# A change to a kernel

A Trainium2 kernel in raw Bass. Each change is traced through the code before it is run; then its result is given, and at the end why.

## The inputs

From the reference program:

~~~python
D_MODEL = 1024
BATCH = 1
SEQ = 512
DEPTH = 1
DEC_BATCH = 1
DEC_SEQ = 1024
PAST_LEN = 128
ATT_HEADS = 4
ATT_QK_DIM = 64
ATT_V_DIM = 2 * ATT_QK_DIM
ATT_WIDTH = ATT_HEADS * ATT_V_DIM
Q_BLOCK = 128
HG_HEADS = 4
HG_K = 128
HG_V = 128
HG_WIDTH = HG_HEADS * HG_V
HG_CHUNK = 64
MIX_WIDTH = ATT_WIDTH + HG_WIDTH
IN_SPLITS = (ATT_HEADS * 2 * ATT_QK_DIM, ATT_HEADS * 2 * ATT_QK_DIM, ATT_WIDTH,
             HG_HEADS * HG_K, HG_HEADS * HG_K, HG_HEADS * HG_K, HG_WIDTH, HG_WIDTH)
IN_WIDTH = sum(IN_SPLITS)
N_EXPERTS = 16
EC_CAPACITY = 2
EXPERT_FF = 1024
EPS = 1e-6
kernel_name = 'hybrid_diffattn_hgrn2_ec_encoder'
_drawn_inputs = setup_inputs
def setup_inputs(seed: int = 0) -> dict:
    key = jax.random.key(seed)
    ks = jax.random.split(key, 20)
    nrm = jax.random.normal
    f32 = jnp.float32
    return {
        'x_prompt': nrm(ks[0], (BATCH, SEQ, D_MODEL), f32),
        'x_sample': nrm(ks[1], (DEC_BATCH, DEC_SEQ, D_MODEL), f32),
        'norm_mix_g': 1.0 + 0.02 * nrm(ks[2], (DEPTH, D_MODEL), f32),
        'w_in': nrm(ks[3], (DEPTH, D_MODEL, IN_WIDTH), f32) * D_MODEL ** -0.5,
        'lambda_q1': 0.1 * nrm(ks[4], (DEPTH, ATT_QK_DIM), f32),
        'lambda_k1': 0.1 * nrm(ks[5], (DEPTH, ATT_QK_DIM), f32),
        'lambda_q2': 0.1 * nrm(ks[6], (DEPTH, ATT_QK_DIM), f32),
        'lambda_k2': 0.1 * nrm(ks[7], (DEPTH, ATT_QK_DIM), f32),
        'diff_subln_g': 1.0 + 0.02 * nrm(ks[8], (DEPTH, ATT_V_DIM), f32),
        'hgrn_lb': 0.5 * nrm(ks[9], (DEPTH, 2, HG_HEADS * HG_K), f32),
        'hgrn_norm_g': 1.0 + 0.02 * nrm(ks[10], (DEPTH, HG_V), f32),
        'w_out': nrm(ks[11], (DEPTH, MIX_WIDTH, D_MODEL), f32) * MIX_WIDTH ** -0.5,
        'norm_ffn_g': 1.0 + 0.02 * nrm(ks[12], (DEPTH, D_MODEL), f32),
        'w_router': nrm(ks[13], (DEPTH, D_MODEL, N_EXPERTS), f32) * D_MODEL ** -0.5,
        'w_gate': nrm(ks[14], (DEPTH, N_EXPERTS, D_MODEL, EXPERT_FF), f32) * D_MODEL ** -0.5,
        'w_up': nrm(ks[15], (DEPTH, N_EXPERTS, D_MODEL, EXPERT_FF), f32) * D_MODEL ** -0.5,
        'w_down': nrm(ks[16], (DEPTH, N_EXPERTS, EXPERT_FF, D_MODEL), f32) * EXPERT_FF ** -0.5,
        'final_norm_g': 1.0 + 0.02 * nrm(ks[17], (D_MODEL,), f32),
    }
def setup_inputs(seed=0):
    import zlib
    import numpy as np
    out = dict(_drawn_inputs(seed))
    spreads = {}
    factors = {'lambda_k1': 3.092,
     'lambda_q2': 3.058,
     'diff_subln_g': 4.29,
     'hgrn_norm_g': 4.728,
     'norm_ffn_g': 4.133,
     'final_norm_g': 2.872}
    for name, (base, spread) in spreads.items():
        noise = np.random.default_rng([zlib.crc32(name.encode()), seed]).standard_normal(out[name].shape)
        drawn = base * np.exp(spread * noise) if base else spread * noise
        out[name] = __import__('jax').numpy.asarray(drawn.astype(out[name].dtype))
    for name, factor in factors.items():
        out[name] = (out[name] * factor).astype(out[name].dtype)
    return out
~~~

## The kernel

This version passes the check below. Parts that the changes do not touch are left out, as marked.

~~~python
import itertools
from contextlib import ExitStack, contextmanager
from dataclasses import dataclass
import numpy as np
import concourse.bass as bass
from concourse import mybir
F32 = mybir.dt.float32
F32R = mybir.dt.float32r
I32 = mybir.dt.int32
U32 = mybir.dt.uint32
ALU = mybir.AluOpType
ACT = mybir.ActivationFunctionType
# ... lines 13 to 15 left out
DT = D // P
# ... lines 17 to 25 left out
EXPERTS = 16
FF = 1024
FT = FF // P
# ... lines 29 to 33 left out
GROUPS = [0, 32, 64]
HALF_S, HALF_P = T_SAMPLE // 2, T_PROMPT // 2
LAST, FIRST = slice(0, CAP_PROMPT), slice(CAP_PROMPT, 2 * CAP_PROMPT)
CHOICE_ROWS = 80
BIG = 3.0e38
def level_masks():
# ... lines 40 to 43 left out
    for k in range(1, 6):
        half = 1 << (k - 1)
# ... lines 46 to 55 left out
        self.sem, self.end = sem, 0
class Signal:
    def __init__(self, line, per, ahead=True, times=HEADS):
        self.sem, self.per = line.sem, per
# ... lines 60 to 62 left out
    def at(self, i, k):
        return i * self.per + (self.start + k + 1)
# ... lines 65 to 90 left out
def keep_clock(pe, bank, ident, count):
    for _ in range(count):
        pe.matmul(bank[:, 0:P], ident[:], ident[:], start=True, stop=True)
class Rounds:
    def __init__(self, sem, table, table_last, shares, index):
        self.sem, self.shares, self.index = sem, shares, index
# ... lines 97 to 102 left out
        self.steps = [(*group, what) for group in paired + joint + last for what in range(3)]
# ... lines 104 to 121 left out
def build(nc, x_s, x_p, g_mix, w_in, lq1, lk1, lq2, lk2, subln, lb_cols, hg_norm, w_out, g_ffn,
# ... lines 123 to 126 left out
    with ExitStack() as whole:
        keep = lambda name, shape, dt=F32: whole.enter_context(nc.sbuf_tensor(name, shape, dt))
        psum = whole.enter_context(nc.psum_tensor("psum", [P, 8 * BLK], F32))
        banks = [psum[:, b * BLK:(b + 1) * BLK] for b in range(8)]
        ident = keep("ident", [P, P])
        aff, aff_last = keep("aff", [CHOICE_ROWS, T_SAMPLE // 2]), keep("aff_last", [CHOICE_ROWS, HALF_P])
        shares, index = keep("shares", [CHOICE_ROWS, P]), keep("index", [CHOICE_ROWS, P], U32)
# ... lines 134 to 140 left out
class Constants:
    def __init__(self, nc, ctx, sem, ident, minus_half, aff, shares, ins):
        keep = lambda name, shape: ctx.enter_context(nc.sbuf_tensor(name, shape, F32))
        self.ins, self.ident, self.minus_half, self.aff, self.shares = ins, ident, minus_half, aff, shares
# ... lines 145 to 156 left out
    def load_ident(self, sp):
        sp.dma_start(self.ident[:], self.ins["ident"]).then_inc(self.ident_in, 16)
# ... lines 159 to 215 left out
def overlay(nc, ctx, size, layouts):
# ... lines 217 to 220 left out
    ctx.enter_context(nc.sbuf_tensor(f"held_{next(iter(layouts[0]))}", [P, size // 4], F32))
# ... lines 222 to 277 left out
        m.gate, m.at = of[f"gate{end}"], of[f"at{end}"]
# ... lines 279 to 291 left out
def normalise(sem, g, T, x, g_mix, consts, tiles, mem, before=None, turned_dram=None):
# ... lines 293 to 308 left out
        def body(step):
            kind, t = step
            if kind == "turn":
                if g == 0 and t == 0:
                    pe.wait_ge(consts.ident_in, 16)
                pe.wait_ge(scaled.sem, scaled.at(0, t))
                for b in range(2):
                    if t >= len(tiles):
                        read = hi_done if before else lo_done
                        pe.wait_ge(read.sem, read.at(0, 2 * (t - len(tiles)) + b))
                    elif before:
                        pe.wait_ge(before.signals["lo_done"].sem, before.signals["lo_done"].last(0))
                    for n in range(4):
                        mm = pe.transpose(bank(t, b)[:, n * P:(n + 1) * P],
                                          mem.h[t % H][:, (4 * b + n) * P:(4 * b + n + 1) * P], consts.ident[:])
                    mm.then_inc(turned.sem, 1)
        return body
    def scalar(act):
        def body(step):
            kind, t = step
            if kind == "square":
                act.wait_ge(x_in[t].sem, x_in[t].last(0))
                if t:
                    act.wait_ge(squared.sem, squared.at(0, t - 1))
                act.activation(mem.junk[:], mem.xt[t][:], ACT.Square, accum_out=ss[:, t:t + 1]).then_inc(squared.sem, 1)
            elif kind == "split" and before:
                if t >= 2:
                    act.wait_ge(stored[t % 2], 16 * (t // 2))
                for b in range(2):
                    act.wait_ge(turned.sem, turned.at(0, 2 * t + b))
                    act.copy(mem.turned[t % 2][:, 4 * b:4 * b + 4, :], chunked(bank(t, b))).then_inc(hi_done.sem, 1)
                act.wait_ge(hi_done.sem, hi_done.at(0, 2 * t + 1))
                act.dma_start(turned_dram.rearrange("(n p) c -> p n c", p=P)[:, :, t * P:(t + 1) * P],
                              mem.turned[t % 2]).then_inc(stored[t % 2], 16)
            elif kind == "split":
                for b in range(2):
                    act.wait_ge(turned.sem, turned.at(0, 2 * t + b))
                    act.copy(mem.hT_hi[:, 4 * b:4 * b + 4, t * P:(t + 1) * P], chunked(bank(t, b))).then_inc(hi_done.sem, 1)
        return body
    def vector(dve):
        def body(step):
            kind, t = step
            if kind == "square":
                dve.wait_ge(squared.sem, squared.at(0, t))
                dve.tensor_scalar(ms[:, t:t + 1], ss[:, t:t + 1], 1.0 / D, EPS, ALU.mult, ALU.add).then_inc(summed.sem, 1)
            elif kind == "scale":
                if t == 0:
                    dve.wait_ge(g_in.sem, g_in.last(0))
                dve.wait_ge(powed.sem, powed.at(0, t))
                if t >= H:
                    dve.wait_ge(turned.sem, turned.at(0, 2 * (t - H) + 1))
                dve.scalar_tensor_tensor(mem.h[t % H][:], mem.xt[t][:], rstd[:, t:t + 1], mem.g_row[:],
                                         ALU.mult, ALU.mult).then_inc(scaled.sem, 1)
            elif kind == "split" and not before:
                for b in range(2):
                    dve.wait_ge(hi_done.sem, hi_done.at(0, 2 * t + b))
                    part = (slice(None), slice(4 * b, 4 * b + 4), slice(t * P, (t + 1) * P))
                    dve.tensor_tensor(mem.hT_lo[part], chunked(bank(t, b)), mem.hT_hi[part].bitcast(F32),
                                      ALU.subtract).then_inc(lo_done.sem, 1)
        return body
    def gpsimd(pool):
        def body(step):
            kind, t = step
            if kind == "square":
                pool.wait_ge(summed.sem, summed.at(0, t))
                pool.tensor_tensor(rstd[:, t:t + 1], ms[:, t:t + 1], consts.minus_half[:, 0:1], ALU.pow).then_inc(powed.sem, 1)
# ... lines 375 to 388 left out
        def body(step):
            q = step[1]
            act.wait_ge(loaded[q], 16)
            if 2 * q >= HALF:
                act.wait_ge(summed.sem, summed.last(HEADS - 1))
            act.copy(half_of(0, q), of(mem.hT_raw, q)).then_inc(hi_done.sem, 1)
        return body
    def vector(dve):
        def body(step):
            q = step[1]
            dve.wait_ge(hi_done.sem, hi_done.at(0, q))
            dve.tensor_tensor(half_of(1, q), of(mem.hT_raw, q), half_of(0, q).bitcast(F32),
                              ALU.subtract).then_inc(lo_done.sem, 1)
# ... lines 402 to 405 left out
class Projection:
    def __init__(self, sem, T, cols, ring, by_dve, banks, w_in, mem, before=None, rows=None):
        self.by_block = before is None
        self.cols, self.ring, self.mem, self.banks, self.before, self.rows = cols, ring, mem, banks, before, rows
        self.w = w_in.rearrange("(n p) c -> p n c", p=P)
        self.NB = T // BLK
# ... lines 412 to 420 left out
        for k in range(2):
            uses = []
            for t in range(len(cols)):
                for b in range(self.NB):
                    if self.bank_of(t, b) == k:
                        if t in by_dve:
                            uses.append(((t, b), self.land_dve, by_dve.index(t) * self.NB + b))
# ... lines 428 to 432 left out
    def load(self, sp, j, column, u):
        part = self.w[:, (u % 2) * HALF:(u % 2 + 1) * HALF, self.cols[u // 2]:self.cols[u // 2] + BLK]
        src = part[:, :, 0:P] if column is None else part[:, :, P:][:, :, bass.ds(column, P)]
        if self.before and column is None and u < self.ring:
# ... lines 437 to 443 left out
    def split_hi(self, act, j, u, first):
        if self.before and first and u < 2:
# ... lines 446 to 450 left out
        if self.by_block and first and u == 2:
# ... lines 452 to 458 left out
    def multiply(self, pe, j, u, b, part, first):
        tile, half = divmod(u, 2)
# ... lines 461 to 464 left out
        if self.rows and first and not self.by_block and (u, b, part) == (1, 0, 0):
            pe.wait_ge(self.rows.sem, self.rows.last(0))
        if half == 0 and part == 0:
            bank = self.bank_of(tile, b)
            if self.before and first and self.uses[bank].uses[0][0] == (tile, b):
                pe.wait_ge(*self.before.uses[bank].before(HEADS, self.before.uses[bank].uses[0][0]))
            if self.rows and first and u == 0:
# ... lines 472 to 478 left out
        for n in range(part * HALF // CUTS, (part + 1) * HALF // CUTS):
            k = half * HALF + n
# ... lines 481 to 486 left out
    def piece(self, n):
        u, b, part = n // (CUTS * self.NB), n // CUTS % self.NB, n % CUTS
        steps = [("unit", u, b, part)]
        if b == 0 and part == 0 and u + 1 < self.units:
            steps.insert(0, ("split", u + 1))
        if b == self.NB - 1 and part == CUTS - 1 and u % 2:
            steps.append(("land", u // 2))
        return steps
def weight(step, NB):
    return 0 if step[0] in ("squares", "mean") else 2 if step[0] != "level" else NB + 2 if NB == 2 else 3
def beside(slots, proj, lead=0):
    pieces = CUTS * proj.units * proj.NB
    out, done, passed = [("split", 0)], 0, 0
    counted = lambda step: weight(step, proj.NB)
    total = sum(map(counted, slots))
    for step in slots:
# ... lines 503 to 509 left out
def beside_at(slots, proj):
    out = [("split", 0)]
    for step in slots:
# ... lines 513 to 523 left out
    for step in host:
# ... lines 525 to 530 left out
def turning(NT, pairs):
    out = [("square", 0), ("square", 1)]
    for t in range(NT + pairs - 1):
        if t < NT:
            out += [("scale", t), ("turn", t)]
        if t + 2 < NT:
            out.append(("square", t + 2))
        if t >= pairs - 1:
            out.append(("split", t - pairs + 1))
    return out
def mix(nc, ctx, x_s, x_p, g_mix, w_in, lq1, lk1, lq2, lk2, subln, lb_cols, hg_norm, w_out, g_ffn, w_router,
        masks_in, dist_in, ident_in, ident, minus_half, psum, banks, aff, aff_last, shares, index, index_cols, gate_cols, h2_dram, y_dram, turned_dram):
    sem = ctx.enter_context(semaphores(nc, "m"))
    consts = Constants(nc, ctx, sem, ident, minus_half, aff, shares,
                       {"ident": ident_in, "lq1": lq1, "lk1": lk1, "lq2": lq2, "lk2": lk2, "lb_cols": lb_cols,
# ... lines 546 to 555 left out
    o = project_out(sem, (x_s, x_p), w_out, g_ffn, w_router, consts, banks, mem_o, aff, aff_last, shares, index, index_cols, gate_cols, h2_dram, y_dram, u_p.signals["lo_done"], h_p, a_p)
    o_early, o_beside, o_tiles = o.stages
    into_attention = lambda step: weight(step[1], 2) if step[0] == "h" else 0
    joined = []
    for h, a in ((h_s, a_s), (h_p, a_p)):
        pieces = [("a", step) for step in a.stages[0] if step[0] != "take"]
# ... lines 562 to 567 stand in the diff
        joined[1][at:at] = [("o", s) for s in of]
    any_of_a = lambda step: step[0] == "a"
    unpacked = [("u", step) for step in u_p.stages[0]]
    at_step = {("scores", 0, 0): [("h", ("split", 0))], ("weigh", 0): unpacked[2:3], ("exp", 1, 1): unpacked[3:4]}
    in_lone = {("norm", 1): [step for _, step in unpacked[0:2]]}
    crossing = []
    for step in a_s.stages[3]:
# ... lines 575 to 578 left out
        elif step[1] not in (0, 11):
            crossing += [("h", s) for n in range(CUTS) for s in h_p.proj.piece(CUTS * (step[1] - 1) + n)]
        crossing += at_step.get(step, ())
    at_tile = {("split", 2): [("split", 0)], ("split", 3): [("split", 1)], ("turn", 5): [("unit", 0, 0, 0)],
               ("turn", 6): [("unit", 0, 0, 1)], ("turn", 7): [("unit", 1, 0, 0)], ("split", 7): [("unit", 1, 0, 1)]}
    first_tiles = [s for step in turning(T_SAMPLE // P, 2)
                   for s in [("n", step), *(("h", of) for of in at_tile.get(step, ()))]]
    begun = [("unit", 0, 1, 0), ("unit", 0, 1, 1), ("split", 2), ("unit", 1, 1, 0), ("unit", 1, 1, 1)]
    done = [of for steps in at_tile.values() for of in steps] + begun
# ... lines 588 to 592 left out
    for step in a_p.stages[3]:
        if step[0] not in ("pieces", "piece"):
            ending.append(("a", step))
        ending += [("o", s) for s in o_beside.get(step, ())]
    def program(eng, bodies, tile, made):
        n, h, a, (unpacked,) = bodies
        def heads(body, steps, units, then=None, lone_steps={}, other=tile):
            for lone in (False, True):
                with ExitStack() as loop:
                    i = HEADS - 2 if lone else loop.enter_context(eng.Fori(0, HEADS - 2))
                    for step in steps:
                        if step != ("split", 0):
# ... lines 605 to 608 left out
                        if step == ("unit", units - 1, 0, 0):
                            if not lone:
                                body(("split", 0), i, i + 2)
                            elif then:
                                then(("split", 0), None, 0)
        for kind, step in first_tiles:
# ... lines 615 to 619 left out
        for kind, step in opening:
            if kind == "h":
                h[0](step, None, 0)
                if step == ("unit", h_s.proj.units - 1, 0, 0):
                    h[0](("split", 0), 0, 1)
            else:
                n[1](step)
        for g, (hs, ats) in enumerate(((h_s, a_s), (h_p, a_p))):
            heads(h[g], hs.stages[1], hs.proj.units, a[g], in_heads if g else {})
            for kind, step in joined[g]:
                if kind == "h":
                    h[g](step, HEADS - 1, None)
                elif kind == "a" and step != ("split", 0):
# ... lines 633 to 635 left out
                if kind == "a" and step == ("unit", ats.proj.units - 1, 0, 0):
                    a[g](("split", 0), 0, 1)
            heads(a[g], ats.stages[1], ats.proj.units, None, {} if g else in_lone, unpacked)
            if g == 0:
                for kind, step in crossing:
# ... lines 641 to 644 left out
                    else:
                        h[1](step, None, 0)
                        if step == ("unit", h_p.proj.units - 1, 0, 0):
                            h[1](("split", 0), 0, 1)
        for kind, step in ending:
# ... lines 650 to 653 left out
        for step in o_tiles:
# ... lines 655 to 694 left out
def hgrn(sem, g, T, w_in, masks_in, consts, banks, mem, after, rows):
    plain, sem = sem, lambda name: plain(f"h_{name}")
    NT, NB = T // P, T // BLK
    ident, lb, one_minus_lb, hg_g, carried, minus_half = (
        consts.ident, consts.lb, consts.one_minus_lb, consts.hg_g, consts.carried, consts.minus_half)
    X, FAR, TURN = banks[0:4], banks[4], banks[5]
    V, Q, FF_, FB, G = range(5)
    proj = Projection(sem, T, [COL_HI, COL_HQ, COL_HFF, COL_HFB, COL_HG], 5, [Q, G], banks[6:8], w_in, mem,
# ... lines 703 to 746 left out
        for step in slots:
# ... lines 748 to 775 left out
        at = T // 2 - (T >> (k - 1))
# ... lines 777 to 893 left out
    def scalar(act):
        start_signals(act, [proj.hi, proj.land_act, q_taken, v_rows, far_placed, k_rows, squared])
        taken = {V: v_turned, Q: q_taken, FF_: gates, FB: gates, G: gate_taken}
        def body(step, i, j):
# ... lines 898 to 910 left out
            elif kind == "start":
# ... lines 912 to 914 left out
                for d in range(2):
                    act.copy(mem.q[d][:, 0:T], mem.land[Q][:, 0:T]).then_inc(q_taken.sem, 1)
# ... lines 917 to 948 left out
    def vector(dve):
# ... lines 950 to 953 left out
        def level(d, k, i):
# ... lines 955 to 958 left out
            half = 1 << (k - 1)
# ... lines 960 to 1071 left out
        def body(step, i, j):
            kind = step[0]
            if kind == "start":
                all_mixed(pool)
                pool.wait_ge(o_summed.sem, o_summed.last(i - 1))
                for d in range(2):
                    pool.wait_ge(gates.sem, gates.at(i, d))
                    carry()
                    pool.tensor_scalar(mem.k[d][:, 0:T], mem.f1[d][:, 0:T], -1.0, 1.0, ALU.mult,
                                       ALU.add).then_inc(k_made.sem, 1)
                pool.wait_ge(squared.sem, squared.last(i - 1))
                decays(i, range(1, 2))
                pool.wait_ge(proj.land_dve.sem, proj.land_dve.at(i, 2 * NB - 1))
                pool.wait_ge(mixed.sem, mixed.last(i - 1))
                carry()
                pool.tensor_copy(mem.gate[:, 0:T], mem.land[G][:, 0:T]).then_inc(gate_taken.sem, 1)
            elif kind == "level" and step[1] == 1:
                decays(i, range(2, 8))
            elif kind == "diag":
                pool.wait_ge(summed_up.sem, summed_up.last(i))
                pool.wait_ge(gate_taken.sem, gate_taken.at(i, 0))
                of = mem.masked[0][:, 0:NT * 32].rearrange("p (w t) -> p w t", t=32)
                for n, z in enumerate(range(0, P, 32)):
                    pool.wait_ge(placed.sem, placed.at(i, n - 1))
                    carry(slice(z, z + 32))
                    pool.tensor_copy(mem.at[z:z + 32, 0:NT, z:z + 32], of[z:z + 32, :, :]).then_inc(placed.sem, 1)
            elif kind == "mean":
                b = step[1]
                pool.wait_ge(placed.sem, placed.last(i))
                pool.wait_ge(mean.sem, mean.at(i, b))
                pool.wait_ge(normed.sem, normed.at(i, b - NB))
                cols = slice(BC * b, BC * (b + 1))
                pool.tensor_tensor(rstd[:, cols], ms[:, cols], minus_half[:, 0:BC], ALU.pow).then_inc(powed.sem, 1)
# ... lines 1105 to 1108 left out
def attention(sem, g, T, w_in, dist_in, consts, banks, mem, before):
    plain, sem = sem, lambda name: plain(f"a_{name}")
    NT, NB = T // P, T // BLK
    ident, slope_cols, neg_lam, att_g, carried, minus_half = (
        consts.ident, consts.slope_cols, consts.neg_lam, consts.att_g, consts.carried, consts.minus_half)
    TURN, OUT = banks[4], banks[5]
    Q, K, V = range(3)
    proj = Projection(sem, T, [COL_AQ, COL_AK, COL_AV], 3, [], banks[6:8], w_in, mem, before.proj)
    dist_ready = sem("dist_ready").sem
# ... lines 1118 to 1140 left out
    for t in range(NT + 1):
# ... lines 1142 to 1160 left out
        if turned_out:
            slots += [("piece", CUTS * (t + 1)), ("mix", t // BC - 1)]
        if 0 < t < NT:
            slots.append(("weigh", t))
        if t == NT - 1:
            slots.append(("take", 0))
# ... lines 1167 to 1170 left out
        elif NB == 2:
            slots += [("take", 1), ("pieces", NT + 1)]
# ... lines 1173 to 1177 left out
    if NB == 1:
        slots.append(("take", 1))
    slots += [("pieces", n) for n in range(NT + NB, last)] + [("mix", NB - 1)]
    alone = [s for s in slots if s[0] not in ("pieces", "piece", "take")]
    first = [("pieces", n) for n in range(last)]
    first[4 * NB:4 * NB] = [("take", 0), ("take", 1)]
    first = beside_at(first, proj)
    stages = first, beside_at(slots, proj), alone, [s for s in slots if s[0] != "take"]
    def score_banks(t, j):
        return banks[2 * j:2 * j + 2] if NB == 2 else [banks[2 * j + t % 2]]
    def apart(step):
        return step[0] == "turn" and step[2] == 1 and (step[1] >= NT - 2 or step[1] == 0)
    def bank_of(step):
        if step in (("v_rows", 1), ("turn", 0, 1)):
# ... lines 1192 to 1194 left out
    for step in slots:
        if step[0] == "v_rows" and step[1] == 0:
            turn_uses.append((step, v_rows, step[1]))
        if step[0] == "turn" and not apart(step):
            turn_uses.append((step, w_rows, NB * step[1] + step[2]))
        if step[0] == "mix":
# ... lines 1201 to 1214 left out
    def loads(sp, behind_first=None):
# ... lines 1216 to 1222 left out
        sp.dma_start(mem.dist[:], dist_in).then_inc(dist_ready, 16)
# ... lines 1224 to 1227 left out
    def tensor(pe):
        start_signals(pe, [proj.summed, v_turned, scored, w_turned, summed, o_turned])
        def body(step, i, j):
            kind = step[0]
            if kind == "unit":
                proj.multiply(pe, j, *step[1:], i is None)
            elif kind == "v_rows":
# ... lines 1235 to 1240 left out
                for n in range(BC):
                    at = b * BLK + n * P
                    mm = pe.transpose(bank_of(step)[:, n * P:(n + 1) * P], mem.land[V][:, at:at + P], ident[:])
# ... lines 1244 to 1253 left out
            elif kind == "turn":
# ... lines 1255 to 1264 left out
                for n in range(BC):
                    at = b * BLK + n * P
                    mm = pe.transpose(bank_of(step)[:, n * P:(n + 1) * P], weights[t % 2][:, at:at + P], ident[:])
# ... lines 1268 to 1278 left out
            elif kind == "mix":
# ... lines 1280 to 1282 left out
                for n in range(BC):
                    mm = pe.transpose(TURN[:, n * P:(n + 1) * P], mem.normed[:, n, :], ident[:])
                mm.then_inc(o_turned.sem, 1)
        return body
    def scalar(act):
        start_signals(act, [proj.hi, proj.land_act, k_first, q_first, v_rows, exped, w_rows, squared])
        def body(step, i, j):
            kind = step[0]
            if kind == "split":
                proj.split_hi(act, j, step[1], i is None)
            elif kind == "land":
                n = step[1]
                if i is None:
                    held = before.signals[{Q: "v_turned", K: "q_taken", V: "gates"}[n]]
# ... lines 1297 to 1307 left out
                act.wait_ge(v_turned.sem, v_turned.at(i, b))
                act.wait_ge(summed.sem, summed.last(i - 1))
                act.copy(mem.v[:, b * BC:(b + 1) * BC, :], chunked(bank_of(step))).then_inc(v_rows.sem, 1)
            elif kind == "take":
                m = step[1]
                if m == 0:
                    act.wait_ge(proj.land_act.sem, proj.land_act.at(j, NB * K + NB - 1))
                    if i is None:
                        for held in (before.signals[name] for name in ("mixed", "o_summed", "gates", "gate_taken")):
                            act.wait_ge(held.sem, held.last(HEADS - 1))
                    act.wait_ge(scored.sem, scored.last(j - 1))
                    for of in range(2):
                        act.copy(k_both[of][rows_of(of), 0:T], mem.land[K][rows_of(of), 0:T]).then_inc(k_first.sem, 1)
                for half in range(2):
                    high = act.activation(q_hi[m][rows_of(half), 0:T], mem.land[Q][rows_of(m), 0:T], ACT.Copy,
# ... lines 1323 to 1331 left out
            elif kind == "turn":
# ... lines 1333 to 1345 left out
    def vector(dve):
        carry = Carrier(dve, carried[0], minus_half)
        start_signals(dve, [proj.lo, slopes, taken, biased, ratio, weighed, scales, rescaled, normed, mixed])
        def body(step, i, j):
            kind = step[0]
            if kind == "split":
                proj.split_lo(dve, j, step[1])
            elif kind == "take":
                dve.wait_ge(dist_ready, 16 * (g + 1))
                if i is None:
                    dve.wait_ge(before.signals["squared"].sem, before.signals["squared"].last(HEADS - 1))
                m = step[1]
                dve.wait_ge(scored.sem, scored.last(j - 1))
                if m == 0:
                    for of in range(2):
                        dve.wait_ge(k_first.sem, k_first.at(j, of))
                        made = dve.tensor_tensor(k_both[of][rows_of(1 - of), 0:T], mem.land[K][rows_of(of), 0:T],
                                                k_both[of][rows_of(of), 0:T].bitcast(F32), ALU.subtract)
                dve.wait_ge(q_first.sem, q_first.at(j, m))
                for half in range(2):
                    made = dve.scalar_tensor_tensor(q_lo[m][rows_of(half), 0:T], mem.land[Q][rows_of(m), 0:T],
# ... lines 1367 to 1421 left out
            elif kind == "mix":
# ... lines 1423 to 1429 left out
        def body(step, i, j):
            kind = step[0]
            if kind == "mean":
                b = step[1]
                pool.wait_ge(scales.sem, scales.at(i, 4 * b + 3))
                pool.wait_ge(normed.sem, normed.at(i, b - 1))
                pool.tensor_tensor(rstd[:, 0:BC], ms[:, 8:8 + BC], minus_half[:, 0:BC], ALU.pow).then_inc(powed.sem, 1)
# ... lines 1437 to 1440 left out
def project_out(sem, xs, w_out, g_ffn, w_router, consts, banks, mem, aff, aff_last, shares, index, index_cols, gate_cols, h2_dram, y_dram, rows, before_h, before):
    NT = N_TOK // P
    ident, minus_half = consts.ident, consts.minus_half
# ... lines 1444 to 1453 left out
    chosen = Rounds(plain("chosen"), aff, aff_last, shares, index)
# ... lines 1455 to 1461 left out
    def mixed_half(u):
        tile, half = u // 2, 1 - u % 2
        return mem.mixT[tile][:, half * HALF:(half + 1) * HALF, :]
    one, two, three = (slice(first, first + EXPERTS) for first in GROUPS)
# ... lines 1466 to 1472 left out
    def rows_of(t):
        group, at = divmod(t, BC)
        first = GROUPS[group]
        if t >= NT - 2:
            at -= 2
            return aff_last[first:first + EXPERTS, at * P:(at + 1) * P]
        return aff[first:first + EXPERTS, at * P:(at + 1) * P]
# ... lines 1480 to 1485 left out
    beside = {("exp", 0, 1): [("split", 0)], ("weigh", 0): [("split", 1)], ("pieces", 1): [("sum", 0, 0)],
              ("pieces", 2): [("sum", 0, 1)], ("weigh", 1): [("weights", 4), ("weights", 5)], ("pieces", 3): [("sum", 0, 2)],
              ("weigh", 2): [("weights", 6), ("weights", 7)], ("turn", 2, 0): [("sum", 0, 3)],
              ("weigh", 3): [("split", 2), ("split", 3)], ("out", 2): [("sum", 1, 0)], ("piece", 9): [("sum", 1, 1)],
# ... lines 1490 to 1496 left out
    for t in range(NT + 2):
        behind, ahead = (BEHIND.get(n, (0,) * 5) for n in (t, t - 1))
        if t + 1 < NT:
            tiles.append(("split", 2 * t + 2))
        if t < NT:
            tiles.append(("sum", t, 0))
        if t == 2:
            tiles.append(("turn", 0))
# ... lines 1505 to 1508 left out
        if 1 < t <= NT:
            tiles.append(("turn", t - 1))
# ... lines 1511 to 1523 left out
            tiles.append(("split", 2 * t + 3))
# ... lines 1525 to 1532 left out
    def late_loads(sp):
        for held in (before.signals["taken"], before.signals["v_turned"]):
            sp.wait_ge(held.sem, held.last(HEADS - 1))
        for n in range(HALF, DT):
            earlier = slot[:n].count(slot[n])
            if earlier:
                sp.wait_ge(w_lo, n - slot[:n][::-1].index(slot[n]))
# ... lines 1540 to 1558 left out
    def tensor(pe):
        def body(step):
# ... lines 1561 to 1605 left out
            elif kind == "place":
# ... lines 1607 to 1609 left out
                pe.transpose(TURNED[0:EXPERTS, 0:P], a_row, ident[:]).then_inc(shares_turned, 1)
# ... lines 1611 to 1613 left out
            elif kind == "merge":
# ... lines 1615 to 1621 left out
                for n, of in enumerate((index_f, best)):
                    mm = pe.transpose(SUMS[t][n][:, 0:EXPERTS], of[rows, :], ident[rows, rows])
                mm.then_inc(columns_turned, 1)
        return body
    def scalar(act):
        def body(step):
            kind, t = step[0:2]
            if kind == "split":
# ... lines 1630 to 1649 left out
            elif kind == "turn":
# ... lines 1651 to 1675 left out
    def gpsimd(pool):
        def body(step):
            kind, t = step[0:2]
            if kind == "mean":
                pool.wait_ge(mean, t + 1)
                pool.tensor_tensor(rstd[:, t:t + 1], ms[:, t:t + 1], minus_half[:, 0:1], ALU.pow).then_inc(powed, 1)
            elif kind == "back":
                pool.wait_ge(chosen.sem, chosen.ends[1])
                pool.tensor_copy(back_index[one, :], index[two, 0:P][:, ::-1]).then_inc(backed, 1)
                pool.tensor_copy(index_f[one, :], index[one, 0:P]).then_inc(backed, 1)
                pool.tensor_copy(index_f[three, low], index[three, FIRST]).then_inc(backed, 1)
            elif kind == "merge" and t == 0:
                at, _, _, _, ((to, _),) = lists[0]
                pool.wait_ge(merged_s, 2)
                pool.tensor_tensor(apart[at], apart[at], later[at], ALU.mult).then_inc(moved_s, 1)
                pool.wait_ge(moved_s, 1)
                pool.tensor_tensor(index_f[to], index_f[at], apart[at], ALU.add).then_inc(moved_s, 1)
            elif kind == "split":
                u = t
                pool.wait_ge(m_hi, u + 1)
                pool.tensor_tensor(mem.w_lo[:, u % 2, :, :], mixed_half(u),
                                  mem.w_hi[:, u % 2, :, :].bitcast(F32), ALU.subtract).then_inc(m_lo, 1)
        return body
    def vector(dve):
        def body(step):
# ... lines 1701 to 1742 left out
            elif kind == "merge" and t == 0:
                dve.wait_ge(backed, 4)
                at, first, second, before, ((to, _),) = lists[0]
                dve.tensor_tensor(later[at], second, first, ALU.is_gt).then_inc(merged_s, 1)
                dve.scalar_tensor_tensor(apart[at], back_index[at], float(before), index_f[at], ALU.add,
                                         ALU.subtract).then_inc(merged_s, 1)
                dve.tensor_tensor(best[to], first, second, ALU.max).then_inc(merged_s, 1)
            elif kind == "merge" and t == 1:
                dve.wait_ge(chosen.sem, chosen.ends[2])
                dve.tensor_copy(back_index[three, low], index[three, LAST][:, ::-1]).then_inc(merged_p, 1)
                at, first, second, before, results = lists[1]
                dve.tensor_tensor(later[at], second, first, ALU.is_gt).then_inc(merged_p, 1)
# ... lines 1755 to 1757 left out
                for to in results:
                    dve.tensor_tensor(best[to], first, second, ALU.max).then_inc(merged_p, 1)
# ... lines 1760 to 1773 left out
    return Heads(None, (early, beside, tiles), (early_loads, late_loads), tensor, scalar, vector, gpsimd, {})
def experts(nc, ctx, w_gate, w_up, w_down, g_final, ident, minus_half, psum, banks, index_cols, gate_cols, h2_dram, y_dram, out_p, out_s):
    RAW, PARTS, PAIRS, UNITS = 8, 4, EXPERTS // 2, 3 * DT
# ... lines 1777 to 1782 stand in the diff
    with ExitStack() as c:
        sem = c.enter_context(semaphores(nc, "e"))
        sb = lambda name, shape, dt=F32: c.enter_context(nc.sbuf_tensor(name, shape, dt))
        raw = sb("raw", [P, RAW, FF])
        w_hi, w_lo = sb("we_hi", [P, PARTS, FF], F32R), sb("we_lo", [P, PARTS, FF], F32R)
# ... lines 1788 to 1821 left out
        x_hi_made, x_lo_made = Signal(sem("x_hi_made"), 2 * 4), Signal(sem("x_lo_made"), 2 * 4)
# ... lines 1823 to 1835 left out
        def half(p, stage):
            first = (p + {"gate": 0, "up": 1, "down": 0, "turn": 1}[stage]) % 2
            return banks[4 * first:4 * first + 4]
        def pair_of_banks(p, stage, b):
            first = 4 * ((p + {"gate": 0, "up": 1}[stage]) % 2) + 2 * b
            both = psum[:, first * BLK:(first + 2) * BLK].rearrange("p (n c) -> p n c", c=BLK)
# ... lines 1842 to 1844 left out
        def pair_steps(i, late, last):
            out = []
            after = {Q - 1: ("gate", 0), Q: ("silu", 0), 2 * Q - 1: ("up", 0), 2 * Q: ("high", 0), 2 * Q + 1: ("low", 0),
                     3 * Q - 1: ("gate", 1), 3 * Q: ("silu", 1), 4 * Q - 1: ("up", 1), 4 * Q: ("high", 1), 4 * Q + 1: ("low", 1)}
            for p in range(2):
                for n in range(UNITS):
                    ahead = n + PARTS - 1
                    if ahead < UNITS:
                        out.append(("split", i, p, ahead))
                    elif not (last and p == 1):
                        out.append(("split", *next_of(i, p), ahead - UNITS))
                    out.append(("unit", i, p, n))
                    if n in after:
                        out.append((after[n][0], i, p, after[n][1]))
                    if n == 4 * Q + 2 and not (last and p == 1):
                        out.append(("turn", *next_of(i, p)))
                    if late:
                        u = (2 * i + p - FIRST_LATE) * UNITS + n
                        out += [(kind, i, p, q) for later, kind in enumerate(("square", "mean", "norm")) for q in beside(u, later)]
                out.append(("last" if last and p == 1 else "result", i, p))
# ... lines 1865 to 1873 stand in the diff
                    body(*step)
            for i in range(LOOPED, PAIRS):
                for step in pair_steps(i, True, i == PAIRS - 1):
# ... lines 1877 to 1883 left out
        with nc.Block() as block:
            @block.sync
            def _(sp):
# ... lines 1887 to 1900 left out
                    sp.dma_start(to, y[:, s, :]).then_inc(y_out[s], 16)
                def loads(i, late):
                    for p in range(2):
# ... lines 1904 to 1910 stand in the diff
                                w, h = (w_gate, w_up)[n // Q % 2], n // (2 * Q)
                                at = (n % Q) * 2 * P
                                src = w[0, bass.ds(e, 1), at:at + 2 * P, h * BLK:(h + 1) * BLK].rearrange("e (a p) f -> p (e a) f", p=P)
                                to = raw[:, s, :].rearrange("p (a f) -> p a f", f=BLK)
                            else:
                                at = (n - 4 * Q) * P
# ... lines 1917 to 1933 left out
            def _(pe):
                start_signals(pe, [used, turned])
                def body(kind, i, p, n=None):
                    if kind == "gather":
                        if p == 0:
                            keep_clock(pe, half(p, "gate")[0], ident, 28)
                    elif kind == "turn":
                        pe.wait_ge(gathered.sem, gathered.at(i, 16 * p + 31))
                        pe.wait_ge(product.sem, product.at(i, 4 * p - 1))
                        for b, bank in enumerate(half((p - 1) % 2, "turn")):
                            for k in range(2):
                                at = (2 * b + k) * P
                                if p == 0:
# ... lines 1947 to 1960 stand in the diff
                                pe.wait_ge(gate_sum.sem, gate_sum.at(i, 4 * p + 1))
                            elif n == 3 * Q:
                                pe.wait_ge(up_sum.sem, up_sum.at(i, 4 * p + 1))
                            for a in range(2):
                                k = 2 * (n % Q) + a
# ... lines 1966 to 1971 stand in the diff
                                                   stop=(k == DT - 1), skip_group_check=True)
                        else:
                            k = n - 4 * Q
# ... lines 1975 to 1978 left out
                            out = half(p, "down")
                            a, b = hid_hi[sample_slots][:, k, :], hid_lo[:, k, sample_slots]
                            both = hid_both[:, k, :]
                            for h in range(2):
                                u, v = (w[:, s, h * BLK:(h + 1) * BLK] for w in (w_hi, w_lo))
                                first, last = k == 0, k == FT - 1
                                pe.matmul(out[2 + h][:], a, u, start=first, stop=False)
                                pe.matmul(out[2 + h][:], a, v, start=False, stop=False)
                                pe.matmul(out[2 + h][:], b, u, start=False, stop=last)
                                pe.matmul(out[h][:], both, u, start=first, stop=False)
# ... lines 1989 to 1992 left out
            def _(act):
                start_signals(act, [hi, x_hi_made, gate_first, up_first, silued, hid_hi_made, scaled_low, scaled_s])
                def body(kind, i, p, n=None):
                    if kind == "split":
                        s = n % RAW
                        act.wait_ge(raw_in[s].sem, raw_in[s].at(i, 16 * (p * (UNITS // RAW) + n // RAW) + 15))
                        act.wait_ge(used.sem, used.at(i, p * UNITS + n - PARTS))
                        act.copy(w_hi[:, n % PARTS, :], raw[:, s, :]).then_inc(hi.sem, 1)
                    elif kind == "turn":
                        act.wait_ge(used.sem, used.at(i, p * UNITS - FT - 1))
                        for b, bank in enumerate(half((p - 1) % 2, "turn")):
# ... lines 2004 to 2007 left out
                    elif kind == "gate":
                        act.wait_ge(used.sem, used.at(i, p * UNITS + (2 * n + 1) * Q - 1))
# ... lines 2010 to 2013 left out
                    elif kind == "up":
                        act.wait_ge(used.sem, used.at(i, p * UNITS + (2 * n + 2) * Q - 1))
                        for b in range(2):
                            e = 4 * p + 2 * n + b
                            act.wait_ge(hid_lo_made.sem, hid_lo_made.at(i, e - 4))
                            act.copy(hid[:, 2 * (e % 4):2 * (e % 4) + 2, :], pair_of_banks(p, "up", b)[0]).then_inc(up_first.sem, 1)
# ... lines 2020 to 2024 left out
                    elif kind == "high":
                        act.wait_ge(used.sem, used.at(i, p * UNITS - 1))
                        for e in (4 * p + 2 * n, 4 * p + 2 * n + 1):
                            part = (slice(None), slice(2 * (e % 4), 2 * (e % 4) + 2), slice(None))
                            act.wait_ge(product.sem, product.at(i, e))
                            for slots, to in hid_hi.items():
                                made = act.copy(to[part], hid[part][:, :, slots])
                            made.then_inc(hid_hi_made.sem, 1)
                    elif kind == "result":
# ... lines 2034 to 2036 left out
                        for h in range(2):
                            act.activation(low_rows[:, h * BLK:(h + 1) * BLK], half(p, "down")[h][CAP_PROMPT:P, :], ACT.Copy,
                                           scale=gate_cols[CAP_PROMPT:P, 0, bass.ds(2 * i + p, 1)]).then_inc(scaled_low.sem, 1)
                        for h in range(2):
                            act.activation(result_s[:, h * BLK:(h + 1) * BLK], half(p, "down")[2 + h][:], ACT.Copy,
# ... lines 2042 to 2055 left out
                    elif kind == "last":
                        act.wait_ge(used.sem, used.at(i, p * UNITS + UNITS - 1))
                        act.wait_ge(scaled_p.sem, scaled_p.at(i, 2 * p - 1))
                        for h in range(2):
                            act.activation(low_rows[:, h * BLK:(h + 1) * BLK], half(p, "down")[h][CAP_PROMPT:P, :], ACT.Copy,
# ... lines 2061 to 2065 left out
            def _(dve):
                start_signals(dve, [lo, x_lo_made, gate_sum, up_sum, product, hid_lo_made, scaled_p])
                def body(kind, i, p, n=None):
                    if kind == "split":
                        dve.wait_ge(hi.sem, hi.at(i, p * UNITS + n))
                        dve.tensor_tensor(w_lo[:, n % PARTS, :], raw[:, n % RAW, :], w_hi[:, n % PARTS, :].bitcast(F32),
                                          ALU.subtract).then_inc(lo.sem, 1)
                    elif kind == "turn":
                        for b, bank in enumerate(half((p - 1) % 2, "turn")):
# ... lines 2075 to 2078 left out
                            made.then_inc(x_lo_made.sem, 1)
# ... lines 2080 to 2086 left out
                    elif kind == "up":
                        for b in range(2):
                            e = 4 * p + 2 * n + b
                            part = hid[:, 2 * (e % 4):2 * (e % 4) + 2, :]
                            second = pair_of_banks(p, "up", b)[1]
# ... lines 2092 to 2099 left out
                    elif kind == "low":
                        for e in (4 * p + 2 * n, 4 * p + 2 * n + 1):
                            part = (slice(None), slice(2 * (e % 4), 2 * (e % 4) + 2), slice(None))
                            dve.wait_ge(hid_hi_made.sem, hid_hi_made.at(i, e))
                            for slots, high in hid_hi.items():
                                made = dve.tensor_tensor(hid_lo[part][:, :, slots], hid[part][:, :, slots], high[part].bitcast(F32), ALU.subtract)
                            made.then_inc(hid_lo_made.sem, 1)
                    elif kind == "result":
                        for h in range(2):
                            dve.wait_ge(scaled_low.sem, scaled_low.at(i, 2 * p + h))
                            dve.scalar_tensor_tensor(result_p[:, h * BLK:(h + 1) * BLK], half(p, "down")[h][0:CAP_PROMPT, :],
# ... lines 2111 to 2149 left out
                def body(kind, i, p, n=None):
                    if kind == "gather":
                        pool.wait_ge(turned.sem, turned.at(i, 4 * p - 1))
                        carry()
                        e = bass.ds(2 * i + p, 1)
                        pool.tensor_copy(index_p[:, p:p + 1], index_cols[0:CAP_PROMPT, 0, e]).then_inc(indexed.sem, 1)
                        pool.tensor_copy(index_s[:, p:p + 1], index_cols[:, 1, e]).then_inc(indexed.sem, 1)
                        if p == 0:
                            for n, (half_of, second) in enumerate(((slice(0, CAP_PROMPT), 1), (slice(CAP_PROMPT, P), 0))):
                                if n:
                                    pool.wait_ge(indexed.sem, indexed.at(i, 2))
                                pool.tensor_copy(index_both[half_of, :], index_cols[half_of, 0, bass.ds(2 * i + second, 1)]
                                                 ).then_inc(indexed.sem, 1)
                        pool.wait_ge(indexed.sem, indexed.at(i, 2 * p + 3))
                        carry()
                        for rows, index in ((rows_p, index_both[:]), (rows_s, index_s[:, p:p + 1])):
                            if p == 0 or rows is rows_s:
                                pool.indirect_dma_start(rows[:], None, h2_dram, bass.IndirectOffsetOnAxis(ap=index, axis=0)
                                                        ).then_inc(gathered.sem, 16)
                    elif kind == "result":
                        pool.wait_ge(scaled_p.sem, scaled_p.at(i, 2 * p + 1))
                        pool.wait_ge(scaled_s.sem, scaled_s.at(i, 2 * p + 1))
                        carry()
                        for rows, index in ((result_p, index_p), (result_s, index_s)):
                            pool.indirect_dma_start(y_dram, bass.IndirectOffsetOnAxis(ap=index[:, p:p + 1], axis=0), rows[:], None,
                                                    compute_op=ALU.add).then_inc(scattered.sem, 16)
                        pool.wait_ge(scattered.sem, scattered.at(i, 32 * p + 31))
                        pool.sem_inc(written.sem, 1)
# ... lines 2178 to 2252 left out
~~~

## The check

Each version is built for the chip and then run in the instruction-level simulator with its race detector on. The run must end, and the outputs must be finite and agree with the reference within bounds. A version can fail by a data race, a semaphore race, a deadlock, NaN or inf, wrong values, a read of memory that it has not written, or a refusal by the build. The simulator fills memory that was never written with NaN and refuses most reads of bytes that still belong to an earlier tile.

## Change 1, to the kernel above

~~~diff
--- before.py
+++ after.py
@@ -562,6 +562,11 @@
         held = 1 + 3 * a.proj.NB
         joined.append(spread([("h", step) for step in h.stages[2]], pieces[:-held], into_attention)
                       + [("a", ("take", 0)), ("a", ("take", 1))] + pieces[-held:])
+    moved = {("h", ("o", 0)): [("a", ("take", 0)), ("a", ("take", 1))], ("h", ("mix", 0)): [("a", ("unit", 4, 0, 0)), ("a", ("unit", 4, 0, 1))]}
+    for at, steps in moved.items():
+        joined[1] = [step for step in joined[1] if step not in steps]
+        n = joined[1].index(at)
+        joined[1][n:n] = steps
     in_heads, in_last = o_early
     for step, of in in_last.items():
         at = joined[1].index(("h", step)) + 1
@@ -1777,6 +1782,7 @@
     Q = DT // 2
     LATE, SLOTS_Y, NT = 4, 4, N_TOK // P
     FIRST_LATE = EXPERTS - LATE
+    AHEAD = 2
     LOOPED = FIRST_LATE // 2
     of_tiles = [16, 19, 22, 25, 28, 40, 43, 46, 49, 52, 71, 73]
     of_late = [(66, 67), (75, 76), (90, 91)]
@@ -1865,9 +1871,11 @@
             return out
         def run(eng, body):
             body("gather", 0, 0)
-            for n in range(PARTS - 1):
+            for n in range(AHEAD):
                 body("split", 0, 0, n)
-            body("turn", 0, 0)
+            body("turn", 0, 0, "first")
+            for n in range(AHEAD, PARTS - 1):
+                body("split", 0, 0, n)
             body("gather", 0, 1)
             with eng.Fori(0, LOOPED) as i:
                 for step in pair_steps(i, False, False):
@@ -1904,7 +1912,7 @@
                         e = 2 * i + p if late else sp.snap(2 * i + p)
                         for n in range(UNITS):
                             sp.wait_ge(lo.sem, lo.at(i, p * UNITS + n - RAW))
-                            if p == 0 and n == PARTS - 1:
+                            if p == 0 and n == AHEAD:
                                 sp.wait_ge(gathered.sem, gathered.at(0, 31))
                             s = n % RAW
                             if n < 4 * Q:
@@ -1947,14 +1955,14 @@
                                     pe.transpose(bank[:, k * TILE:k * TILE + 2 * CAP_PROMPT], rows_p[:, at:at + P], ident[:])
                                 mm = pe.transpose(bank[:, k * TILE + 2 * CAP_PROMPT:(k + 1) * TILE], rows_s[:, at:at + P], ident[:])
                             mm.then_inc(turned.sem, 1)
+                        if n == "first":
+                            keep_clock(pe, half(0, "up")[0], ident, 16)
                     elif kind == "unit":
                         s = n % PARTS
                         pe.wait_ge(lo.sem, lo.at(i, p * UNITS + n))
                         if n < 4 * Q:
                             stage, h = ("gate", "up")[n // Q % 2], n // (2 * Q)
-                            if n == 0:
-                                pe.wait_ge(x_lo_made.sem, x_lo_made.at(i, 4 * p + 3))
-                            elif n == Q:
+                            if n == Q:
                                 pe.wait_ge(scaled_p.sem, scaled_p.at(i, 2 * p - 1))
                                 pe.wait_ge(scaled_s.sem, scaled_s.at(i, 2 * p - 1))
                             elif n == 2 * Q:
@@ -1966,6 +1974,8 @@
                                 for m in range(HALF):
                                     at = slice(a * BLK + m * P, a * BLK + (m + 1) * P)
                                     out = half(p, stage)[m]
+                                    if n == a == 0:
+                                        pe.wait_ge(x_lo_made.sem, x_lo_made.at(i, 4 * p + m))
                                     pe.matmul(out[:, 0:2 * SLOTS], w_hi[:, s, at], x_parts[p][:, k, :, :], start=(k == 0),
                                               stop=False, skip_group_check=True)
                                     mm = pe.matmul(out[:, SLOTS:2 * SLOTS], w_lo[:, s, at], x_hi[p][:, k, :], start=False,
~~~

### Trace

1. Hunks in order.
 - Hunk 1 edits only `joined[1]`, the list for the last prompt HGRN head joined with the first prompt attention head. It puts `("a", ("take", 0))` and `("a", ("take", 1))` before `("h", ("o", 0))`. It also puts attention units (4,0,0) and (4,0,1) before `("h", ("mix", 0))`.
 - Hunk 2 adds `AHEAD = 2`.
 - Hunk 3 issues two splits, then the first turn tagged `"first"`, then split 2.
 - Hunk 4 moves the `gathered` wait on the load queue from n = 3 to n = 2.
 - Hunk 5 adds 16 clock-keeping matmuls on `half(0, "up")[0]` after the first turn.
 - Hunks 5 and 6 replace one `x_lo_made` wait, index 4p+3, by a wait per bank m, index 4p+m.

2. Hunks 2 to 4: can the expert prologue stall? The load queue brings units 0 and 1, then waits `gathered.at(0, 31)`. Pool's `gather` for p = 0 waits on `turned.at(i, 4 * p - 1)`, which is index -1, and on its own `indexed` counts. No printed line there waits on a load. ScalarE runs split 0, split 1, turn, split 2. Its turn needs the PE's `turned`, and the PE's turn needs `gathered` and `product` index -1. Unit 2 is loaded once `gathered` arrives, so split 2 is fed. The splits keep their order 0, 1, 2, so the `raw_in`, `hi` and `lo` counts are unchanged. No cycle appears here.

3. Hunk 5: who else uses the clock-keeping bank? `half(0, "up")` has first = 1, so it is banks 4 to 7, and the write goes to bank 4. The first turn uses `half((0 - 1) % 2, "turn")`, where first = (1 + 1) % 2 = 0, so banks 0 to 3. VectorE and ScalarE therefore read banks 0 to 3 while the PE writes bank 4. The next PE write there is unit Q with a fresh start, and the Trainium skill's TensorE page says matmuls start and complete in program order. Turns inside `pair_steps` carry no fourth argument, so n is None there. The operands, `ident` against itself, match the existing `gather` call. This is closed.

4. Hunk 6: does a gate matmul overwrite a turn bank still being read? The gate half for p has first = p % 2. The turn half for p has first = ((p - 1) % 2 + 1) % 2 = p % 2, so they are the same four banks. Gate output m goes to bank m. `x_lo_made.at(i, 4 * p + m)` marks VectorE's subtraction from that bank. For n = 0, a = 0, k is 0, and chunk 0 comes from turn bank 0 (`at = (2 * b + k) * P`). Chunk 1, needed at a = 1, comes from the same bank. With four m values, m = 3 waits on 4p+3 before a = 1 begins, so chunks 2 to 7 are covered from n = 1 on. A middle trip, p = 1, m = 2, waits on index 6, the third bank of that turn. VectorE's order behind ScalarE's high part is in left-out lines that the change does not touch. Nothing fails here on the printed lines.

5. Hunk 1: what stood before the takes? In the old list every step of `h.stages[2]` is spread with `pieces[:-held]`, and only then come take 0, take 1 and `pieces[-held:]`. For the prompt, NB = 1 and held = 4. So the takes stood after the whole last HGRN head, its `mix` included. Now they stand before its `("o", 0)`. The moved units stay in order: (4,0,0), (4,0,1), later unit 5.

6. Which waits does a take carry? On ScalarE, take 0 first waits on `land_act` for K. It then runs `for held in (before.signals[name] for name in ("mixed", "o_summed", "gates", "gate_taken")): act.wait_ge(held.sem, held.last(HEADS - 1))` when `i is None`. This list holds attention's first take, the one with no head running (the calling line is left out). `HEADS - 1` is 3, and the HGRN steps in this loop run as `h[g](step, HEADS - 1, None)`. So ScalarE waits for the final `mixed` and `o_summed` increments of the very head that the list is still issuing. No wait was removed or lowered.

7. Can those increments come while ScalarE stands at the take? PE has no printed take step, so it may run `o` and raise `o_summed`. `mixed` is a later matter. Pool's `start` waits `mixed.last(i - 1)` just before rewriting `mem.gate`, so `mixed` marks the reader of the gate, the end of the head. That end needs the output's normalisation. `squared` is in ScalarE's own `start_signals` list, and Pool's `mean` turns `ms` into `rstd`, which `normed` follows. Squares of the output can only follow `o`, and so sit behind take 0 on ScalarE. The Trainium skill's PSUM page calls the ScalarE and VectorE queues strict FIFO, and a wait in a queue holds what is behind it.

8. Could another producer release `mixed` without ScalarE? On VectorE, take 0 waits on `before.signals["squared"]...last(HEADS - 1)`, then on `k_first.at(j, of)`. ScalarE raises `k_first` only after passing its `mixed` wait. VectorE's part of the HGRN `mix` lies behind this take as well. Pool's printed steps contain no mixing, and the PE's transposes would need the normalised rows from behind the blocked queues. The exact line raising HGRN's `mixed` is left out. If it is on ScalarE or VectorE, it sits behind a take that waits for it.

9. Do start offsets satisfy `held.last(3)` early? `at` returns `i * self.per + (self.start + k + 1)`, so the last head's final index is its full count and the earlier heads supply less. The old placement met it only because the whole head was issued first. The loop is ScalarE take 0 → `mixed` of head 3 → the squares behind take 0 on ScalarE. A second loop is VectorE take 0 → `k_first` and `squared` → ScalarE take 0 → VectorE's work behind its take.

10. Weighing. The expert hunks close: the riskiest access there is gate output into a turn bank, closed by `x_lo_made.at(i, 4 * p + m)`. The moved takes wait on the end of a head whose remaining steps are queued behind them. That holds on every schedule and comes before the expert phase begins. The forecast is a hang in the prompt HGRN-to-attention join. The residual doubt is the left-out HGRN lines naming the producer of `mixed`.

Verdict before the run: it deadlocks (chance of passing: 6 in 100).

### Result

The version deadlocked.

~~~text
DeadlockException: Deadlock detected!
simulate(): machine quiescent with 5 timeline(s) still parked — deadlock:
  Core 0: DVE waits for ACT, ACT waits for DVE.
  The program has branches, so an instruction said to be still to come may never run.
  Core 0: DVE is stuck at I-12014 (EventSemaphore, just before kernel.py:1367): m_h_squared (Sem149) is 13 and must be >= 14. ACT I-9172 (Activation, kernel.py:950) would add 1, but comes 12 instructions after I-9158, where ACT is stuck.
  Core 0: ACT is stuck at I-9158 (EventSemaphore, just before kernel.py:1325): m_h_mixed (Sem159) is 13 and must be >= 14. DVE I-12039 (TensorScalarPtr, kernel.py:1061) would add 1, but comes 16 instructions after I-12014, where DVE is stuck.
  Core 0: PL is stuck at I-13433 (EventSemaphore, just before kernel.py:1109): m_h_mean (Sem157) is 13 and must be >= 14. DVE I-12031 (TensorScalarPtr, kernel.py:1045) would add 1, but comes 11 instructions after I-12014, where DVE is stuck.
  Core 0: SP is stuck at I-18943 (FusedRegOps, just before kernel.py:443): m_a_w_lo (Sem171) is 35 and must be >= 36. DVE I-12036 (TensorTensor, kernel.py:457) would add 1, but comes 14 instructions after I-12014, where DVE is stuck; 12 more instructions would add to it.
  Core 0: PE is stuck at I-6233 (EventSemaphore, just before kernel.py:896): m_h_normed (Sem158) is 13 and must be >= 14. DVE I-12034 (TensorTensor, kernel.py:1050) would add 1, but comes 13 instructions after I-12014, where DVE is stuck.
~~~

## Trying a fix

Steps 6 to 9 found it: ACT holds at `m_h_mixed` 13 of 14, DVE at `m_h_squared` 13 of 14, and each needed increment lies behind the other's take. While take 0 keeps these waits, the takes must follow HGRN `("mix", 0)`; their unedited slot supplies that, so only their entry in `moved` goes.

~~~diff
--- before.py
+++ after.py
@@ -563,5 +563,5 @@
         joined.append(spread([("h", step) for step in h.stages[2]], pieces[:-held], into_attention)
                       + [("a", ("take", 0)), ("a", ("take", 1))] + pieces[-held:])
-    moved = {("h", ("o", 0)): [("a", ("take", 0)), ("a", ("take", 1))], ("h", ("mix", 0)): [("a", ("unit", 4, 0, 0)), ("a", ("unit", 4, 0, 1))]}
+    moved = {("h", ("mix", 0)): [("a", ("unit", 4, 0, 0)), ("a", ("unit", 4, 0, 1))]}
     for at, steps in moved.items():
         joined[1] = [step for step in joined[1] if step not in steps]
~~~

Both takes again follow every step of the last HGRN head, so `squared` and `mixed` can reach 14 first. The moved units stay: the PE was stuck in HGRN's `mix`, so it had already passed them without a stall. The new risk is that the expert hunks, which step 10 closed on printed lines, have never run; a fault in a left-out line there could still show. Chance of passing: 85 in 100.

The patched version passed the check.

The pass confirms that the takes' early slot was the fault, and that units (4, 0, 0) and (4, 0, 1) may stand before the last HGRN `mix`; it was not run on a chip. The patch cures the deadlock by giving up the takes' overlap with `o` and `mix`. That the PE was stuck in `mix` was a likely reading, since line 896 is left out. No run tested the expert hunks alone.

## Why change 1 failed

A wait placed in an engine's in-order queue must not need an increment that is made, by that engine or another, only after work queued behind that wait. The Trainium skill's PSUM page calls the ScalarE and VectorE queues strict FIFO, so a chip would hang too (not run). Before the change `joined` put both takes after all of `h.stages[2]`, so every awaited HGRN increment was issued ahead of them.

The trace in hindsight. The verdict was right. Steps 6 to 9 decided it, and step 9's second loop, through `squared` and ScalarE's take, is the reported one. That loop names `k_first` beside `squared`; DVE is stopped at the earlier of the two waits. Step 8 left the producer of `mixed` open, since the line is left out; the message puts it on DVE. Step 6 took this list to hold the `i is None` take with the calling line left out, and the stuck pair bears that out. Step 10 closed the expert hunks on printed lines, and the patched version passed with them in place.

To carry over. When a step is moved earlier in a list shared by several engines, list every wait its body makes on each engine and check that no awaited increment now depends, directly or through other engines, on work queued behind that wait.
